# A change to a kernel

A Trainium2 kernel in raw Bass. Each change is traced through the code before it is run; then its result is given, and at the end why.

## The inputs

From the reference program:

~~~python
D_MODEL = 1024
BATCH = 1
SEQ = 256
DEPTH = 2
DEC_BATCH = 8
DEC_SEQ = 4
PAST_LEN = 2048
PAGE_SIZE = 128
D_MIX = 2 * D_MODEL
D_POOL = D_MIX // 4
POOL_WINDOWS = (2, 4, 8, 16)
POOL_GROUPS = len(POOL_WINDOWS)
POOL_GROUP = D_POOL // POOL_GROUPS
POOL_BUF = max(POOL_WINDOWS) - 1
D_SSM = D_MIX - D_POOL
HEAD_DIM = 64
N_HEADS = D_SSM // HEAD_DIM
N_GROUPS = 4
HEADS_PER_GROUP = N_HEADS // N_GROUPS
D_STATE = 128
CONV_W = 4
CHUNK = 128
D_XBC = D_SSM + 2 * N_GROUPS * D_STATE
D_IN_PROJ = D_POOL + D_SSM + D_XBC + N_HEADS
D_FF = 2816
N_EXPERTS = 8
TOP_K = 2
D_FF_EXPERT = 2816
N_DENSE = (DEPTH + 1) // 2
N_MOE = DEPTH // 2
ALPHA = (2.0 * DEPTH) ** 0.25
BETA = (8.0 * DEPTH) ** -0.25
LN_EPS = 1e-5
RMS_EPS = 1e-6
kernel_name = "pool_ssd_hybrid_decode_step"
~~~

The reference program's inputs, by name, type and shape:

~~~text
x_prompt: float32 [1, 256, 1024]
x_sample: float32 [8, 4, 1024]
state_pool: float32 [2, 8, 15, 512]
state_conv: float32 [2, 8, 3, 2560]
state_ssm: float32 [2, 8, 24, 64, 128]
w_in: float32 [2, 1024, 4632]
conv_w: float32 [2, 4, 2560]
conv_b: float32 [2, 2560]
dt_bias: float32 [2, 24]
A_log: float32 [2, 24]
D_skip: float32 [2, 24]
ssm_norm_w: float32 [2, 1536]
pool_w: float32 [2, 4, 128, 128]
pool_scale: float32 [2, 512]
w_out: float32 [2, 2048, 1024]
ln1_g: float32 [2, 1024]
ln1_b: float32 [2, 1024]
ln2_g: float32 [2, 1024]
ln2_b: float32 [2, 1024]
ffn_w_gate: float32 [1, 1024, 2816]
ffn_w_up: float32 [1, 1024, 2816]
ffn_w_down: float32 [1, 2816, 1024]
router_w: float32 [1, 1024, 8]
router_b: float32 [1, 8]
moe_w_gate: float32 [1, 8, 1024, 2816]
moe_w_up: float32 [1, 8, 1024, 2816]
moe_w_down: float32 [1, 8, 2816, 1024]
~~~

## The kernel

This version passes the check below. Parts that the changes do not touch are left out, as marked.

~~~python
from contextlib import ExitStack
import numpy as np
import concourse.bass as bass
from concourse import mybir
F32 = mybir.dt.float32
F32R = mybir.dt.float32r
I32 = mybir.dt.int32
ALU = mybir.AluOpType
ACT = mybir.ActivationFunctionType
AX = mybir.AxisListType
P = 128
D = 1024
SEQ = 256
NB, DL = 8, 4
NS = NB * DL
T = SEQ + NS
KD = D // P
D_POOL, D_SSM, N_STATE, N_GRP, NH, HD = 512, 1536, 128, 4, 24, 64
D_XBC = D_SSM + 2 * N_GRP * N_STATE
D_IN = D_POOL + D_SSM + D_XBC + NH
CW = 4
HIST = CW - 1
PB = 15
WINDOWS = (2, 4, 8, 16)
D_FF = 2816
NE = 8
DEPTH = 2
ALPHA = (2.0 * DEPTH) ** 0.25
LN_EPS, RMS_EPS = 1e-5, 1e-6
XT = D_XBC // P
ST = D_SSM // P
GT = ST // N_GRP
MT = (D_POOL + D_SSM) // P
FT = D_FF // P
HG = NH // N_GRP
CSEG = HIST + DL
CLINE = HIST + SEQ + NB * CSEG + 1
CS0 = HIST + SEQ
COUT = CLINE - 1 - HIST
PSEG = PB + DL
PLINE = PB + SEQ + NB * PSEG
PS0 = PB + SEQ
UNIT = 2048
RING = 3
AHEAD = 2
FFN_SET = 3 * [0, 1, 0] + [1, 0]
U_WIN, U_WOUT, U_GU, U_DN = 18, 8, 22, 11
L_BASE = (0, U_WIN + U_WOUT + U_GU + U_DN)
TILE_BANKS = 6
SCAT = (0, 1, 2, 3, 4, 7)
U_MOE = L_BASE[1] + U_WIN + U_WOUT
FCH = [(c * 512, min(512, D_FF - c * 512)) for c in range(6)]
def expert_units():
    out = []
    def down(c):
        f0, w = FCH[c]
        if w == 512:
            out.extend([("d", c, 0), ("d", c, 1)])
        else:
            out.append(("d", c, 2))
    for c, (f0, w) in enumerate(FCH):
        for kind in "gu":
            if w == 512:
                out.extend([(kind, c, 0), (kind, c, 1)])
            else:
                out.append((kind, c, 2))
        if c:
            down(c - 1)
    down(len(FCH) - 1)
    return out
EXPERT = expert_units()
U_EXP = len(EXPERT)
assert U_EXP % RING == 0
C_ID, C_TRI, C_TRI2, C_ONES, C_BLK2, C_STRI, C_IOTA = (i * P for i in range(7))
C_REV = 7 * P
C_INVC = C_REV + NE
C_BM = C_INVC + 4 * 16
C_VAL = C_BM + NB
C_N = C_VAL + 3
# ... lines 80 to 97 left out
R_CW, R_CB, R_NW, R_PS, R_A = 0, CW * XT, CW * XT + XT, CW * XT + XT + ST, CW * XT + XT + ST + N_GRP
R_L1G, R_L1B, R_L2G, R_L2B, R_B = 0, KD, 2 * KD, 3 * KD, 4 * KD
class Unit:
    def __init__(self, k, it=0, per=0):
        assert per % RING == 0
        self.slot = k % RING
        self.n = k + per * it if per else k
        self.round = k // RING + (per // RING) * it if per else k // RING
    @property
    def multiplied(self):
        return self.n + RING + 1
class Count:
    def __init__(self, sem):
        self.sem, self.n, self.it, self.per = sem, 0, 0, 0
    def value(self):
        return self.n + self.per * self.it if self.per else self.n
    def loop(self, it, per, times):
        return _Loop(self, it, per, times)
class _Loop:
    def __init__(self, count, it, per, times):
        self.c, self.new, self.times = count, (it, per), times
    def __enter__(self):
        c = self.c
        self.start = c.n
        c.it, c.per = self.new
        return c
    def __exit__(self, *error):
        c = self.c
        if error[0] is None:
            assert c.n - self.start == self.new[1], (c.n - self.start, self.new[1])
        c.n = self.start + self.new[1] * self.times
        c.it, c.per = 0, 0
class Order:
    def __init__(self, engine, sem):
        self.engine, self.own, self.last = engine, Count(sem), None
    def did(self, ins, event=None):
        c = event or self.own
        ins.then_inc(c.sem, 1)
        c.n += 1
        self.last = c
        return ins
    def sync(self):
        self.engine.wait_ge(self.last.sem, self.last.value())
def trunk(nc, x_prompt, x_sample, state_pool, state_conv, state_ssm, w_in, conv_w, conv_b, dt_bias, A_log, D_skip,
# ... lines 142 to 144 left out
    with ExitStack() as ctx:
        base = -(-nc.sbuf_base // 64) * 64
        end = nc.sbuf_usable_end
        def at(name, shape, offset, dt=F32):
            size = 4 * int(np.prod(shape[1:]))
            assert offset % 32 == 0, name
            assert base + offset + size <= end, (name, base + offset + size, end)
            return nc.alloc_sbuf_tensor_at(name, shape, dt, offset=base + offset)
        sems = {}
        def sem(name):
            if name not in sems:
                sems[name] = ctx.enter_context(nc.semaphore(name))
            return sems[name]
        class Memory:
            def __init__(self, o):
                self.o = o
            def take(self, name, shape, dt=F32):
                t = at(name, shape, self.o, dt)
                self.o += -(-4 * int(np.prod(shape[1:])) // 32) * 32
                return t
# ... lines 165 to 194 left out
        zer = m.take("zer", [P, T], F32R)
        arena = m.o
        def ar(o):
            return Memory(arena + o)
# ... lines 199 to 252 left out
        xtokh = m.take("xtokh", [P, 3, D], F32R)
        xtokl = m.take("xtokl", [P, 3, D], F32R)
        acc = m.take("acc", [P, 3, D])
        xgh = m.take("xgh", [P, KD, P], F32R)
        xgl = m.take("xgl", [P, KD, P], F32R)
        pick = m.take("pick", [P, 3, P], F32R)
        back = m.take("back", [P, 3 * P], F32R)
        gsl = [m.take(f"gsl{i}", [P, 512]) for i in range(2)]
        hex_ = [m.take(f"hex{i}", [P, 512]) for i in range(2)]
        assert True
        hTh = [m.take(f"hTh{i}", [P, 4, P], F32R) for i in range(2)]
        hTl = [m.take(f"hTl{i}", [P, 4, P], F32R) for i in range(2)]
        yf = m.take("yf", [P, D])
        yh = m.take("yh", [P, D], F32R)
        yl = m.take("yl", [P, D], F32R)
        gbc = m.take("gbc", [P, D])
        bbc = m.take("bbc", [P, D])
        gslot = m.take("gslot", [P, 8])
        rt = {n: m.take("rt_" + n, [P, 3, NE]) for n in ("lg", "c1", "oh1", "lg2", "c2", "oh2", "G", "M", "t")}
        posm = m.take("posm", [P, 3, NE])
        r3 = {n: m.take("r3_" + n, [P, 8]) for n in ("v1", "r1", "v2", "r2", "d", "e", "g1", "g2", "st0", "st1", "mv", "rs")}
        cnti = m.take("cnti", [P, 8], I32)
        stat = m.take("stat", [P, 12])
        bank = [ctx.enter_context(nc.psum_tensor(f"bank{i}", [P, 512], F32)) for i in range(8)]
# ... lines 277 to 282 left out
        iota = cst[:, C_IOTA:C_IOTA + P]
        def csamples(line, k0=0, n=DL):
            return line.rearrange("p (b k) -> p b k", k=CSEG)[:, :, k0:k0 + n]
        def by_sample(ap):
            return ap.rearrange("p (b k) -> p b k", k=DL)
# ... lines 288 to 290 left out
        used = sem("used")
        def split_hi(act, u):
            act.wait_ge(landed[u.slot], 16 * u.round + 16)
            act.wait_ge(used, u.n + 1)
            nc.scalar.copy(hi[u.slot][:, :], raw[u.slot][:, :]).then_inc(hi_done, 1)
        def split_lo(dve, u):
            dve.wait_ge(hi_done, u.n + 1)
            nc.vector.tensor_tensor(lo[u.slot][:, :], raw[u.slot][:, :], hi[u.slot][:, :].bitcast(F32),
                                    ALU.subtract).then_inc(split_done, 1)
        def three(out, wh, wl, mh, ml, start, stop):
            nc.tensor.matmul(out, wh, mh, start=start, stop=False, skip_group_check=True)
            nc.tensor.matmul(out, wh, ml, start=False, stop=False, skip_group_check=True)
            return nc.tensor.matmul(out, wl, mh, start=False, stop=stop, skip_group_check=True)
        def three_t(out, xh_, xl_, wh, wl, start, stop):
            nc.tensor.matmul(out, xh_, wh, start=start, stop=False, skip_group_check=True)
            nc.tensor.matmul(out, xl_, wh, start=False, stop=False, skip_group_check=True)
            return nc.tensor.matmul(out, xh_, wl, start=False, stop=stop, skip_group_check=True)
        def zero(out, n, m_=P):
            nc.tensor.matmul(out, zer[:, 0:m_], zer[:, 0:n], start=True, stop=False, skip_group_check=True)
        def add(out, a, b, stop=False):
            return nc.tensor.matmul(out, a, b, start=False, stop=stop, skip_group_check=True)
        def view(t, w):
            return t[:, :].rearrange("p (k c) -> p k c", c=w)
# ... lines 314 to 321 left out
        XCOL = D_POOL + D_SSM
        NL = 3 + DEPTH * 12 + 3
# ... lines 324 to 328 left out
            def first(out, src):
                nonlocal loads
                sp.dma_start(out, src).then_inc(q, 16)
                loads += 1
# ... lines 333 to 351 left out
            def load(u, w, src):
                sp.wait_ge(split_done, u.n + 1)
                sp.dma_start(view(raw[u.slot], w), src).then_inc(landed[u.slot], 16)
# ... lines 355 to 420 left out
        def tile_out(l, n):
            return TILE_BANKS + 2 * U_WIN * l + n
# ... lines 423 to 445 left out
                pool.wait_ge(sem("tile_out"), tile_out(l, XT))
# ... lines 447 to 452 left out
                pool.wait_ge(sem("tile_out"), tile_out(l, XT + N_GRP))
# ... lines 454 to 512 left out
        def _(act):
            A = nc.scalar
            ev = Order(act, sem("act_did"))
            C = {}
            def did(ins, name=None):
                if name is None:
                    return ev.did(ins)
                if name not in C:
                    C[name] = Count(sem(name))
                return ev.did(ins, C[name])
            for name, n in (("tile_out", TILE_BANKS), ("yf_done", 2)):
                A.sem_inc(sem(name), n)
                C[name] = Count(sem(name))
                C[name].n = n
# ... lines 527 to 540 left out
            for l in range(DEPTH):
# ... lines 542 to 557 left out
                def conv_in(u, j, c):
                    act.wait_ge(used, u.multiplied)
                    for h in range(2):
                        o = bank[2 * j + h]
                        cc = bass.ds(c + h, 1)
                        did(A.copy(xpad[:, cc, HIST:HIST + SEQ], o[:, 0:SEQ]))
                        did(A.copy(xpad[:, cc, CS0:CS0 + NB * CSEG].rearrange(
                            "p a (b k) -> p (a b) k", k=CSEG)[:, :, HIST:CSEG], by_sample(o[:, SEQ:T])), "tile_out")
                with act.Fori(0, 3) as i:
                    with C["tile_out"].loop(i, 6, 3), ev.own.loop(i, 6, 3):
# ... lines 568 to 580 left out
                                   by_sample(o[:, SEQ:T])), "tile_out")
                with act.Fori(0, 2) as i:
                    with C["tile_out"].loop(i, 6, 2):
# ... lines 584 to 588 left out
                                                 ACT.Silu), "tile_out")
# ... lines 590 to 660 left out
                def norm(v):
                    act.wait_ge(sem("ln_cent"), v + 1)
                    for h in range(2):
                        did(A.activation(lsq[:, 4 * h:4 * h + 4, :], res[:, 4 * h:4 * h + 4, :], ACT.Square), "ln_sq")
                    act.wait_ge(sem("ln_var"), v + 1)
                    did(A.activation(lnt[:, 0, :], lnt[:, 0, :], ACT.Sqrt), "ln_sqrt")
                    off = R_L2B if v % 2 else R_L1B
                    for d in range(KD):
                        act.wait_ge(sem("ln_scaled"), KD * v + d + 1)
                        bias = par_b[l][:, off + d:off + d + 1]
                        did(A.activation(xT[:, d, :], res[:, d, :], ACT.Identity, bias=bias))
                        did(A.activation(xh[:, d, :], res[:, d, :], ACT.Identity, bias=bias), "x_done")
                norm(2 * l)
                b += U_WOUT
                if l == 0:
                    def silus(up, s):
                        act.wait_ge(used, up.n + RING)
                        did(A.activation(sg[s][:, 0, :], bank[4 * s][:, 0:T], ACT.Silu))
                        did(A.activation(sg[s][:, 1, :], bank[4 * s + 1][:, 0:T], ACT.Silu), "silu_done")
                    def upper(s, f, nth):
                        act.wait_ge(sem("hf_done"), nth + 2)
                        did(A.copy(hh[:, f, :], hf[s][:, :, :]), "hh_done")
                    with act.Fori(0, 3) as i:
# ... lines 684 to 708 left out
                    did(A.mul(acc[0:n, a, 512 * h:512 * h + 512], o, ALPHA), "acc_begun")
            act.wait_ge(sem("rt_diff"), 1)
            did(A.activation(r3["e"][:, 0:3], r3["d"][:, 0:3], ACT.Exp), "rt_exp")
            def item(it, b, e, per):
                def unit(j):
                    return Unit(b + j, e, per)
                for h in range(2):
                    act.wait_ge(sem("xg_mm"), 4 * it + h + 1)
                    did(A.copy(xgh[:, 4 * h:4 * h + 4, :], bank[h][:, :].rearrange("p (k s) -> p k s", k=4)),
                        "xgh_done")
                act.wait_ge(sem("back_mm"), 2 * it + 1)
                did(A.copy(back[:, 0:T], bank[4][:, 0:T]), "back_done")
                act.wait_ge(sem("back_mm"), 2 * it + 2)
                did(A.copy(gslot[:, 0:1], bank[7][:, 0:1]), "back_done")
                def turned(c):
                    n = FCH[c][1] // P
                    act.wait_ge(sem("hT_mm"), 6 * it + c + 1)
                    did(A.copy(hTh[c % 2][:, 0:n, :], bank[4][:, 0:P * n].rearrange("p (f s) -> p f s", s=P)),
                        "hTh_done")
                for j in range(U_EXP):
                    split_hi(act, unit(j + AHEAD))
                    kind, c, h = EXPERT[j]
                    if kind == "g" and h:
                        act.wait_ge(used, unit(j).multiplied)
                        w = FCH[c][1]
                        did(A.activation(gsl[c % 2][:, 0:w], bank[c % 2][:, 0:w], ACT.Silu), "gate_done")
                        if c:
                            turned(c - 1)
                    if (kind, c, h) == ("d", 4, 0):
                        turned(5)
                act.wait_ge(used, unit(U_EXP - 1).multiplied)
                for h in range(2):
                    did(A.activation(yf[:, 512 * h:512 * h + 512], bank[5 + h][:, :], ACT.Copy,
                                     scale=gslot[:, 0:1]), "yf_done")
                ev.sync()
                did(A.copy(yh[:, :], yf[:, :]), "yh_done")
            def items(base):
                names = dict(xgh_done=2, back_done=2, hTh_done=6, gate_done=6, yf_done=2, yh_done=1)
                with act.Fori(0, NE) as e:
                    with ExitStack() as loops:
                        for name, per in names.items():
                            loops.enter_context(C.setdefault(name, Count(sem(name))).loop(e, per, NE))
                        item(e + base, U_MOE + base * U_EXP, e, U_EXP)
                ev.sync()
            items(0)
            act.wait_ge(sem("count_ready"), 1)
            over = act.value_load(cnti[0:1, 0:1], min_val=0, max_val=T)
# ... lines 756 to 763 left out
        def _(dve):
            V = nc.vector
            ev = Order(dve, sem("dve_did"))
            C = {}
            def did(ins, name=None):
                if name is None:
                    return ev.did(ins)
                if name not in C:
                    C[name] = Count(sem(name))
                return ev.did(ins, C[name])
            def loop(it, times, **names):
                stack = ExitStack()
                for name, per in names.items():
                    stack.enter_context(C.setdefault(name, Count(sem(name))).loop(it, per, times))
                return stack
            V.sem_inc(split_done, RING)
            for name, n in (("hf_done", 1), ("hl_done", 1), ("acc_added", 6)):
                V.sem_inc(sem(name), n)
                C[name] = Count(sem(name))
                C[name].n = n
# ... lines 784 to 788 left out
            for l in range(DEPTH):
# ... lines 790 to 794 left out
                def conv_tile(c, cc, nth):
                    dve.wait_ge(sem("tile_out"), tile_out(l, nth + 1))
                    did(V.tensor_scalar(conv[:, c, 0:COUT], xpad[:, c, 0:COUT], pa[:, cc(R_CW)], pa[:, cc(R_CB)],
                                        ALU.mult, ALU.add))
                    for k in range(1, CW):
                        ev.sync()
                        did(V.scalar_tensor_tensor(conv[:, c, 0:COUT], xpad[:, c, k:k + COUT],
                                                   pa[:, cc(R_CW + XT * k)], conv[:, c, 0:COUT], ALU.mult, ALU.add),
                            "conv_done" if k == CW - 1 else None)
# ... lines 804 to 818 left out
                dve.wait_ge(sem("tile_out"), tile_out(l, XT + N_GRP))
# ... lines 820 to 994 left out
                    def low(d):
                        dve.wait_ge(sem("x_done"), KD * (v + 1) + d + 1)
                        did(V.tensor_tensor(xl[:, d, :], xT[:, d, :], xh[:, d, :].bitcast(F32), ALU.subtract),
                            "x_ready")
# ... lines 999 to 1006 left out
                    def product(up, s, nth):
                        dve.wait_ge(used, up.multiplied)
                        dve.wait_ge(sem("hl_done"), nth + 1)
                        for h in range(2):
                            did(V.tensor_tensor(hf[s][:, h, :], sg[s][:, h, :], bank[4 * s + 2 + h][:, 0:T],
                                                ALU.mult), "hf_done" if h else None)
                    def lower(s, f, nth):
                        dve.wait_ge(sem("hh_done"), nth + 1)
                        did(V.tensor_tensor(hl[:, f, :], hf[s][:, :, :], hh[:, f, :].bitcast(F32), ALU.subtract),
                            "hl_done")
# ... lines 1017 to 1037 left out
            R = {k: t[:, :, :] for k, t in rt.items()}
            def col(name):
                return r3[name][:, 0:3]
            def wide(name):
                return r3[name][:, 0:3].unsqueeze(2).to_broadcast([P, 3, NE])
# ... lines 1043 to 1072 left out
            did(V.tensor_tensor(R["G"], R["oh2"], wide("g2"), ALU.mult))
            ev.sync()
            did(V.tensor_tensor(R["G"], R["G"], R["t"], ALU.add))
            did(V.tensor_tensor(R["M"], R["oh1"], R["oh2"], ALU.add))
            ev.sync()
            did(V.tensor_tensor(R["M"], R["M"], cst[:, C_VAL:C_VAL + 3].unsqueeze(2).to_broadcast([P, 3, NE]),
                                ALU.mult), "marks_ready")
            dve.wait_ge(sem("pos_mm"), 1)
            did(V.scalar_tensor_tensor(posm[:, :, :], bank[7][:, 0:3 * NE].rearrange("p (a e) -> p a e", a=3), 1.0,
                                       R["M"], ALU.add, ALU.mult))
            did(V.tensor_reduce(r3["r1"][:, 3:4], bank[7][:, 64:64 + NE], AX.X, ALU.max))
            ev.sync()
            did(V.tensor_scalar(posm[:, :, :], posm[:, :, :], -1.0, None, ALU.add))
            did(V.tensor_copy(cnti[:, 0:1], r3["r1"][:, 3:4]), "count_ready")
            for a in range(3):
                n = P if a < 2 else NS
                for h in range(2):
                    dve.wait_ge(sem("xtokh_done"), 2 * a + h + 1)
                    w = slice(512 * h, 512 * h + 512)
                    did(V.tensor_tensor(xtokl[0:n, a, w], bank[2 * a + h][0:n, :], xtokh[0:n, a, w].bitcast(F32),
                                        ALU.subtract), "xtokl_done")
            did(V.memset(back[:, T:3 * P].bitcast(F32), 0.0), "xtokl_done")
            ev.sync()
            def item(it, b, e, per):
                def unit(j):
                    return Unit(b + j, e, per)
                for a in range(3):
                    did(V.tensor_scalar(pick[:, a, :], iota, posm[:, a, bass.ds(e, 1)], None, ALU.is_equal),
                        "pick_ready")
                for h in range(2):
                    dve.wait_ge(sem("xg_mm"), 4 * it + 3 + h)
                    did(V.tensor_copy(xgl[:, 4 * h:4 * h + 4, :], bank[2 + h][:, :].rearrange("p (k s) -> p k s", k=4)),
                        "xgl_done")
                def turned(c):
                    n = FCH[c][1] // P
                    dve.wait_ge(sem("hTh_done"), 6 * it + c + 1)
                    did(V.tensor_tensor(hTl[c % 2][:, 0:n, :], bank[4][:, 0:P * n].rearrange("p (f s) -> p f s", s=P),
                                        hTh[c % 2][:, 0:n, :].bitcast(F32), ALU.subtract), "hTl_done")
                for j in range(U_EXP):
                    split_lo(dve, unit(j + AHEAD))
                    kind, c, h = EXPERT[j]
                    if kind == "g" and h and c:
                        turned(c - 1)
                    if kind == "u" and h:
                        w = FCH[c][1]
                        dve.wait_ge(used, unit(j).multiplied)
                        dve.wait_ge(sem("gate_done"), 6 * it + c + 1)
                        if c >= 2:
                            dve.wait_ge(sem("hT_mm"), 6 * it + c - 1)
                        did(V.tensor_tensor(hex_[c % 2][:, 0:w], gsl[c % 2][:, 0:w], bank[2 + c % 2][:, 0:w],
                                            ALU.mult), "h_ready")
                    if (kind, c, h) == ("d", 4, 0):
                        turned(5)
                dve.wait_ge(sem("yh_done"), it + 1)
                did(V.tensor_tensor(yl[:, :], yf[:, :], yh[:, :].bitcast(F32), ALU.subtract), "yl_done")
                for a in range(3):
                    n = P if a < 2 else NS
                    for h in range(2):
                        dve.wait_ge(sem("scat_mm"), 6 * it + 2 * a + h + 1)
                        w = slice(512 * h, 512 * h + 512)
                        did(V.tensor_tensor(acc[0:n, a, w], acc[0:n, a, w], bank[SCAT[2 * a + h]][0:n, :], ALU.add),
                            "acc_added")
                ev.sync()
            def items(base):
                with dve.Fori(0, NE) as e:
                    with loop(e, NE, pick_ready=3, xgl_done=2, hTl_done=6, h_ready=6, yl_done=1, acc_added=6):
                        item(e + base, U_MOE + base * U_EXP, e, U_EXP)
            dve.wait_ge(sem("acc_begun"), 6)
            items(0)
            over = dve.value_load(cnti[0:1, 0:1], min_val=0, max_val=T)
            with dve.If(over > P):
                for r in range(2):
                    did(V.tensor_scalar(posm[:, :, :], posm[:, :, :], -float(P), None, ALU.add), "posm_next")
                    ev.sync()
                    items(NE * (r + 1))
            dve.wait_ge(sem("ln_bc"), 32)
            for a in range(3):
                n = P if a < 2 else NS
# ... lines 1151 to 1168 left out
        def _(pe):
            M = nc.tensor
            def mm(out, a, b_, start=True, stop=True):
                return M.matmul(out, a, b_, start=start, stop=stop, skip_group_check=True)
            def turn(out, in_, k=P):
                return M.transpose(out, in_, ident[0:k, 0:k])
            M.sem_inc(used, RING)
# ... lines 1176 to 1187 left out
            for l in range(DEPTH):
# ... lines 1189 to 1199 left out
                def columns(u, j, free):
                    pe.wait_ge(split_done, u.n + RING + 1)
                    free()
                    for h in range(2):
                        for k in range(KD):
                            wh = view(hi[u.slot], 256)[:, k, P * h:P * h + P]
                            wl = view(lo[u.slot], 256)[:, k, P * h:P * h + P]
                            last = three(bank[j + h][:, 0:T], wh, wl, xh[:, k, :], xl[:, k, :], k == 0, k == KD - 1)
                    last.then_inc(used, 1)
# ... lines 1209 to 1211 left out
                                lambda: pe.wait_ge(sem("tile_out"), tile_out(l, 6 * i + 2 * j - 4)))
# ... lines 1213 to 1220 left out
                pe.wait_ge(sem("tile_out"), tile_out(l, 2 * U_WIN))
# ... lines 1222 to 1278 left out
                    def sums(g):
                        if g >= 2:
                            pe.wait_ge(sem("seg_ready"), 4 * q + g - 1)
                        for x in range(HG):
                            o = bank[2 * (g % 2) + x // 4][:, n * (x % 4):n * (x % 4) + n]
                            s_ = selc[:, HG * g + x:HG * g + x + 1].to_broadcast([NH, P])
                            mm(o, s_, cumTh[:, w], True, False)
                            last = mm(o, s_, cumTl[:, w], False, True)
                        last.then_inc(sem("bc_mm"), 1)
                    def inside(g):
                        k = 4 * q + g
                        pe.wait_ge(sem("decay_masked"), k + 1)
                        pe.wait_ge(sem("y_diag"), k)
                        for x in range(HG):
                            h = HG * g + x
                            last = mm(bank[5][HD * (x % 2):HD * (x % 2) + HD, n * (x // 2):n * (x // 2) + n],
                                      xdt[0:n, HD * h:HD * h + HD], dec[g % 2][0:n, x, 0:n])
                        last.then_inc(sem("ydiag_mm"), 1)
# ... lines 1297 to 1346 left out
                def rows(u, mh, ml, k0, start, stop):
                    pe.wait_ge(split_done, u.n + RING + 1)
                    for kk in range(2):
                        for d in range(KD):
                            wh = view(hi[u.slot], D)[:, kk, P * d:P * d + P]
                            wl = view(lo[u.slot], D)[:, kk, P * d:P * d + P]
                            kx = bass.ds(k0 + kk, 1) if not isinstance(k0, int) else slice(k0 + kk, k0 + kk + 1)
                            last = three(bank[d][:, 0:T], wh, wl, mh[:, kx, :], ml[:, kx, :],
                                         start and kk == 0, stop and kk == 1)
                    last.then_inc(used, 1)
# ... lines 1357 to 1362 left out
                def norm(v):
                    for d in range(KD):
                        pe.wait_ge(sem("ln_res"), KD * v + d + 1)
                        last = mm(bank[0][:, 0:T], ones, res[:, d, :], d == 0, d == KD - 1)
                    last.then_inc(sem("ln_mean"), 1)
                    for d in range(KD):
                        pe.wait_ge(sem("ln_sq"), 2 * v + d // 4 + 1)
                        last = mm(bank[1][:, 0:T], ones, lsq[:, d, :], d == 0, d == KD - 1)
                    last.then_inc(sem("ln_varmm"), 1)
                    pe.wait_ge(sem("x_ready"), KD * (v + 2))
                norm(2 * l)
                if l == 0:
                    def pair(un, s, need):
                        pe.wait_ge(sem("hf_done"), need)
                        for x in range(2):
                            columns(un(x), 4 * s + 2 * x, lambda: None)
# ... lines 1379 to 1383 left out
                    b += U_GU
                    pe.wait_ge(sem("hl_done"), 12)
                    for d in range(KD):
                        zero(bank[d][:, 0:T], T)
# ... lines 1388 to 1414 left out
            last.then_inc(sem("pos_mm"), 1)
            pe.wait_ge(sem("xtokl_done"), 7)
            pe.wait_ge(sem("acc_begun"), 6)
            pe.wait_ge(sem("count_ready"), 1)
            def item(it, b, e, per):
                def unit(j):
                    return Unit(b + j, e, per)
                pe.wait_ge(sem("pick_ready"), 3 * it + 3)
                pe.wait_ge(sem("acc_added"), 6 * it + 6)
                for half, x in enumerate((xtokh, xtokl)):
                    for h in range(2):
                        for k in range(4 * h, 4 * h + 4):
                            for a in range(3):
                                n = P if a < 2 else NS
                                last = mm(bank[2 * half + h][:, P * (k % 4):P * (k % 4) + P],
                                          x[0:n, a, P * k:P * k + P], pick[0:n, a, :], a == 0, a == 2)
                        last.then_inc(sem("xg_mm"), 1)
                for a in range(3):
                    n = P if a < 2 else NS
                    last = turn(bank[4][:, P * a:P * a + n], pick[0:n, a, :].bitcast(F32), n)
                last.then_inc(sem("back_mm"), 1)
                for a in range(3):
                    last = mm(bank[7][:, 0:1], pick[:, a, :].bitcast(F32), rt["G"][:, a, bass.ds(e, 1)], a == 0,
                              a == 2)
                last.then_inc(sem("back_mm"), 1)
                pe.wait_ge(sem("xgh_done"), 2 * it + 2)
                pe.wait_ge(sem("xgl_done"), 2 * it + 2)
                def turns(c):
                    pe.wait_ge(sem("h_ready"), 6 * it + c + 1)
                    if c:
                        pe.wait_ge(sem("hTl_done"), 6 * it + c)
                    else:
                        pe.wait_ge(sem("back_done"), 2 * it + 2)
                    for f in range(FCH[c][1] // P):
                        last = turn(bank[4][:, P * f:P * f + P], hex_[c % 2][:, P * f:P * f + P])
                    last.then_inc(sem("hT_mm"), 1)
                for j in range(U_EXP):
# ... lines 1452 to 1455 left out
                    if kind in "gu":
                        if kind == "g" and c >= 2 and h != 1:
                            pe.wait_ge(sem("h_ready"), 6 * it + c - 1)
                        o = bank[c % 2 + (0 if kind == "g" else 2)][:, 0:w]
                        ks = range(4 * h, 4 * h + 4) if h < 2 else range(KD)
# ... lines 1461 to 1463 left out
                    else:
                        if h != 1:
                            pe.wait_ge(sem("hTl_done"), 6 * it + c + 1)
                        if c == 0 and h == 0:
                            pe.wait_ge(sem("yf_done"), 2 * it + 2)
                        nf = w // P
                        for y_ in ((h,) if h < 2 else (0, 1)):
                            vw = 512 if h < 2 else D
                            x0 = 0 if h < 2 else 512 * y_
                            for f in range(nf):
                                last = three_t(bank[5 + y_][:, :], hTh[c % 2][:, f, :], hTl[c % 2][:, f, :],
                                               view(hi[u.slot], vw)[:, f, x0:x0 + 512],
                                               view(lo[u.slot], vw)[:, f, x0:x0 + 512],
                                               c == 0 and f == 0, c == 5 and f == nf - 1)
                    last.then_inc(used, 1)
                    if kind == "g" and h and c:
                        turns(c - 1)
                    if (kind, c, h) == ("d", 4, 0):
                        turns(5)
                pe.wait_ge(sem("yl_done"), it + 1)
                for a in range(3):
                    for h in range(2):
                        o = bank[SCAT[2 * a + h]]
                        w = slice(512 * h, 512 * h + 512)
                        mm(o[:, :], back[:, P * a:P * a + P], yh[:, w], True, False)
                        mm(o[:, :], back[:, P * a:P * a + P], yl[:, w], False, True).then_inc(sem("scat_mm"), 1)
            def items(base):
                with pe.Fori(0, NE) as e:
                    item(e + base, U_MOE + base * U_EXP, e, U_EXP)
            items(0)
            over = pe.value_load(cnti[0:1, 0:1], min_val=0, max_val=T)
            with pe.If(over > P):
                for r in range(2):
                    items(NE * (r + 1))
_INS = ['x_prompt', 'x_sample', 'state_pool', 'state_conv', 'state_ssm', 'w_in', 'conv_w', 'conv_b', 'dt_bias',
        'A_log', 'D_skip', 'ssm_norm_w', 'pool_w', 'pool_scale', 'w_out', 'ln1_g', 'ln1_b', 'ln2_g', 'ln2_b',
        'ffn_w_gate', 'ffn_w_up', 'ffn_w_down', 'router_w', 'router_b', 'moe_w_gate', 'moe_w_up', 'moe_w_down']
_OUTS = [(1, SEQ, D), (NB, DL, D), (DEPTH, 1, PB, D_POOL), (DEPTH, 1, HIST, D_XBC), (DEPTH, 1, NH, HD, N_STATE),
         (DEPTH, NB, PB, D_POOL), (DEPTH, NB, HIST, D_XBC), (DEPTH, NB, NH, HD, N_STATE)]
def kernel(**inputs):
# ... lines 1504 to 1507 left out
    for name in _INS + ["consts"]:
        a = shape_constants() if name == "consts" else np.ascontiguousarray(inputs[name])
        arrays[f"in_{name}_dram"] = a
        args.append(nc.dram_tensor(f"in_{name}_dram", a.shape, mybir.dt.from_np(a.dtype), kind="ExternalInput").ap())
    for i, shape in enumerate(_OUTS):
        args.append(nc.dram_tensor(f"out_{i}_dram", shape, F32, kind="ExternalOutput").ap())
# ... lines 1514 to 1517 left out
~~~

## The check

Each version is built for the chip and then run in the instruction-level simulator with its race detector on. The run must end, and the outputs must be finite and agree with the reference within bounds. A version can fail by a data race, a semaphore race, a deadlock, NaN or inf, wrong values, a read of memory that it has not written, or a refusal by the build. The simulator fills memory that was never written with NaN and refuses most reads of bytes that still belong to an earlier tile.

## Change 1, to the kernel above

~~~diff
--- before.py
+++ after.py
@@ -47,7 +47,7 @@
 U_WIN, U_WOUT, U_GU, U_DN = 18, 8, 22, 11
 L_BASE = (0, U_WIN + U_WOUT + U_GU + U_DN)
 TILE_BANKS = 6
-SCAT = (0, 1, 2, 3, 4, 7)
+TAIL = (7, 1, 3, 4, 7, 1)
 U_MOE = L_BASE[1] + U_WIN + U_WOUT
 FCH = [(c * 512, min(512, D_FF - c * 512)) for c in range(6)]
 def expert_units():
@@ -70,6 +70,11 @@
     return out
 EXPERT = expert_units()
 U_EXP = len(EXPERT)
+J_OUT = 1
+J_SCATTER = 2
+J_BACK = 10
+J_PICK = 12
+J_GATHER = EXPERT.index(("u", 5, 2))
 assert U_EXP % RING == 0
 C_ID, C_TRI, C_TRI2, C_ONES, C_BLK2, C_STRI, C_IOTA = (i * P for i in range(7))
 C_REV = 7 * P
@@ -259,17 +264,15 @@
         back = m.take("back", [P, 3 * P], F32R)
         gsl = [m.take(f"gsl{i}", [P, 512]) for i in range(2)]
         hex_ = [m.take(f"hex{i}", [P, 512]) for i in range(2)]
-        assert True
         hTh = [m.take(f"hTh{i}", [P, 4, P], F32R) for i in range(2)]
         hTl = [m.take(f"hTl{i}", [P, 4, P], F32R) for i in range(2)]
-        yf = m.take("yf", [P, D])
         yh = m.take("yh", [P, D], F32R)
         yl = m.take("yl", [P, D], F32R)
         gbc = m.take("gbc", [P, D])
         bbc = m.take("bbc", [P, D])
         gslot = m.take("gslot", [P, 8])
         rt = {n: m.take("rt_" + n, [P, 3, NE]) for n in ("lg", "c1", "oh1", "lg2", "c2", "oh2", "G", "M", "t")}
-        posm = m.take("posm", [P, 3, NE])
+        posm = m.take("posm", [P, 3, NE + 1])
         r3 = {n: m.take("r3_" + n, [P, 8]) for n in ("v1", "r1", "v2", "r2", "d", "e", "g1", "g2", "st0", "st1", "mv", "rs")}
         cnti = m.take("cnti", [P, 8], I32)
         stat = m.take("stat", [P, 12])
@@ -520,7 +523,7 @@
                 if name not in C:
                     C[name] = Count(sem(name))
                 return ev.did(ins, C[name])
-            for name, n in (("tile_out", TILE_BANKS), ("yf_done", 2)):
+            for name, n in (("tile_out", TILE_BANKS),):
                 A.sem_inc(sem(name), n)
                 C[name] = Count(sem(name))
                 C[name].n = n
@@ -709,17 +712,19 @@
                     did(A.mul(acc[0:n, a, 512 * h:512 * h + 512], o, ALPHA), "acc_begun")
             act.wait_ge(sem("rt_diff"), 1)
             did(A.activation(r3["e"][:, 0:3], r3["d"][:, 0:3], ACT.Exp), "rt_exp")
+            def gathered(it):
+                for h in range(2):
+                    act.wait_ge(sem("xg_mm"), 2 * it + h + 1)
+                    did(A.copy(xgh[:, 4 * h:4 * h + 4, :], bank[2 * h][:, :].rearrange("p (k s) -> p k s", k=4)),
+                        "xgh_done")
+            def outputs(last):
+                act.wait_ge(used, last)
+                for h in range(2):
+                    did(A.activation(yh[:, 512 * h:512 * h + 512], bank[5 + h][:, :], ACT.Copy,
+                                     scale=gslot[:, 0:1]), "yh_done")
             def item(it, b, e, per):
                 def unit(j):
                     return Unit(b + j, e, per)
-                for h in range(2):
-                    act.wait_ge(sem("xg_mm"), 4 * it + h + 1)
-                    did(A.copy(xgh[:, 4 * h:4 * h + 4, :], bank[h][:, :].rearrange("p (k s) -> p k s", k=4)),
-                        "xgh_done")
-                act.wait_ge(sem("back_mm"), 2 * it + 1)
-                did(A.copy(back[:, 0:T], bank[4][:, 0:T]), "back_done")
-                act.wait_ge(sem("back_mm"), 2 * it + 2)
-                did(A.copy(gslot[:, 0:1], bank[7][:, 0:1]), "back_done")
                 def turned(c):
                     n = FCH[c][1] // P
                     act.wait_ge(sem("hT_mm"), 6 * it + c + 1)
@@ -728,28 +733,31 @@
                 for j in range(U_EXP):
                     split_hi(act, unit(j + AHEAD))
                     kind, c, h = EXPERT[j]
+                    if j == J_OUT:
+                        outputs(unit(0).multiplied)
                     if kind == "g" and h:
                         act.wait_ge(used, unit(j).multiplied)
                         w = FCH[c][1]
                         did(A.activation(gsl[c % 2][:, 0:w], bank[c % 2][:, 0:w], ACT.Silu), "gate_done")
                         if c:
                             turned(c - 1)
+                    if j == J_BACK:
+                        act.wait_ge(sem("back_mm"), it + 1)
+                        did(A.copy(back[:, 0:T], bank[7][:, 0:T]))
+                        did(A.copy(gslot[:, 0:1], bank[7][:, T:T + 1]), "back_done")
+                    if j == J_GATHER + 1:
+                        gathered(it + 1)
                     if (kind, c, h) == ("d", 4, 0):
                         turned(5)
-                act.wait_ge(used, unit(U_EXP - 1).multiplied)
-                for h in range(2):
-                    did(A.activation(yf[:, 512 * h:512 * h + 512], bank[5 + h][:, :], ACT.Copy,
-                                     scale=gslot[:, 0:1]), "yf_done")
-                ev.sync()
-                did(A.copy(yh[:, :], yf[:, :]), "yh_done")
             def items(base):
-                names = dict(xgh_done=2, back_done=2, hTh_done=6, gate_done=6, yf_done=2, yh_done=1)
+                names = dict(xgh_done=2, back_done=1, hTh_done=6, gate_done=6, yh_done=2)
                 with act.Fori(0, NE) as e:
-                    with ExitStack() as loops:
+                    with ev.own.loop(e, 1, NE), ExitStack() as loops:
                         for name, per in names.items():
                             loops.enter_context(C.setdefault(name, Count(sem(name))).loop(e, per, NE))
                         item(e + base, U_MOE + base * U_EXP, e, U_EXP)
-                ev.sync()
+                outputs(Unit(U_MOE + (base + NE) * U_EXP - 1).multiplied)
+            gathered(0)
             items(0)
             act.wait_ge(sem("count_ready"), 1)
             over = act.value_load(cnti[0:1, 0:1], min_val=0, max_val=T)
@@ -777,7 +785,7 @@
                     stack.enter_context(C.setdefault(name, Count(sem(name))).loop(it, per, times))
                 return stack
             V.sem_inc(split_done, RING)
-            for name, n in (("hf_done", 1), ("hl_done", 1), ("acc_added", 6)):
+            for name, n in (("hf_done", 1), ("hl_done", 1), ("acc_added", 1)):
                 V.sem_inc(sem(name), n)
                 C[name] = Count(sem(name))
                 C[name].n = n
@@ -1078,11 +1086,13 @@
             did(V.tensor_tensor(R["M"], R["M"], cst[:, C_VAL:C_VAL + 3].unsqueeze(2).to_broadcast([P, 3, NE]),
                                 ALU.mult), "marks_ready")
             dve.wait_ge(sem("pos_mm"), 1)
-            did(V.scalar_tensor_tensor(posm[:, :, :], bank[7][:, 0:3 * NE].rearrange("p (a e) -> p a e", a=3), 1.0,
+            did(V.scalar_tensor_tensor(posm[:, :, 0:NE], bank[7][:, 0:3 * NE].rearrange("p (a e) -> p a e", a=3), 1.0,
                                        R["M"], ALU.add, ALU.mult))
             did(V.tensor_reduce(r3["r1"][:, 3:4], bank[7][:, 64:64 + NE], AX.X, ALU.max))
             ev.sync()
-            did(V.tensor_scalar(posm[:, :, :], posm[:, :, :], -1.0, None, ALU.add))
+            did(V.tensor_scalar(posm[:, :, NE:NE + 1], posm[:, :, 0:1], -1.0 - P, None, ALU.add))
+            ev.sync()
+            did(V.tensor_scalar(posm[:, :, 0:NE], posm[:, :, 0:NE], -1.0, None, ALU.add))
             did(V.tensor_copy(cnti[:, 0:1], r3["r1"][:, 3:4]), "count_ready")
             for a in range(3):
                 n = P if a < 2 else NS
@@ -1091,18 +1101,32 @@
                     w = slice(512 * h, 512 * h + 512)
                     did(V.tensor_tensor(xtokl[0:n, a, w], bank[2 * a + h][0:n, :], xtokh[0:n, a, w].bitcast(F32),
                                         ALU.subtract), "xtokl_done")
-            did(V.memset(back[:, T:3 * P].bitcast(F32), 0.0), "xtokl_done")
+            did(V.memset(gslot[:, :], 0.0))
+            did(V.memset(back[:, :].bitcast(F32), 0.0), "xtokl_done")
             ev.sync()
-            def item(it, b, e, per):
+            def choose(e):
+                for a in range(3):
+                    did(V.tensor_scalar(pick[:, a, :], iota, posm[:, a, e], None, ALU.is_equal), "pick_ready")
+            def gathered(it):
+                for h in range(2):
+                    dve.wait_ge(sem("xgh_done"), 2 * it + h + 1)
+                    did(V.tensor_tensor(xgl[:, 4 * h:4 * h + 4, :], bank[2 * h][:, :].rearrange("p (k s) -> p k s", k=4),
+                                        xgh[:, 4 * h:4 * h + 4, :].bitcast(F32), ALU.subtract), "xgl_done")
+            def outputs(s):
+                for h in range(2):
+                    dve.wait_ge(sem("yh_done"), 2 * s + h + 1)
+                    w = slice(512 * h, 512 * h + 512)
+                    did(V.scalar_tensor_tensor(yl[:, w], bank[5 + h][:, :], gslot[:, 0:1], yh[:, w].bitcast(F32),
+                                               ALU.mult, ALU.subtract), "yl_done")
+            def scattered(s, r, o):
+                a, h = r // 2, r % 2
+                n = P if a < 2 else NS
+                w = slice(512 * h, 512 * h + 512)
+                dve.wait_ge(sem("scat_mm"), 6 * s + r + 1)
+                did(V.tensor_tensor(acc[0:n, a, w], acc[0:n, a, w], o[0:n, :], ALU.add), "acc_added")
+            def item(it, s, b, e, per):
                 def unit(j):
                     return Unit(b + j, e, per)
-                for a in range(3):
-                    did(V.tensor_scalar(pick[:, a, :], iota, posm[:, a, bass.ds(e, 1)], None, ALU.is_equal),
-                        "pick_ready")
-                for h in range(2):
-                    dve.wait_ge(sem("xg_mm"), 4 * it + 3 + h)
-                    did(V.tensor_copy(xgl[:, 4 * h:4 * h + 4, :], bank[2 + h][:, :].rearrange("p (k s) -> p k s", k=4)),
-                        "xgl_done")
                 def turned(c):
                     n = FCH[c][1] // P
                     dve.wait_ge(sem("hTh_done"), 6 * it + c + 1)
@@ -1111,6 +1135,13 @@
                 for j in range(U_EXP):
                     split_lo(dve, unit(j + AHEAD))
                     kind, c, h = EXPERT[j]
+                    if j == J_OUT:
+                        outputs(s)
+                    if j == J_PICK:
+                        dve.wait_ge(sem("back_mm"), it + 1)
+                        choose(bass.ds(e + 1, 1))
+                    if j == J_GATHER + 1:
+                        gathered(it + 1)
                     if kind == "g" and h and c:
                         turned(c - 1)
                     if kind == "u" and h:
@@ -1123,28 +1154,27 @@
                                             ALU.mult), "h_ready")
                     if (kind, c, h) == ("d", 4, 0):
                         turned(5)
-                dve.wait_ge(sem("yh_done"), it + 1)
-                did(V.tensor_tensor(yl[:, :], yf[:, :], yh[:, :].bitcast(F32), ALU.subtract), "yl_done")
-                for a in range(3):
-                    n = P if a < 2 else NS
-                    for h in range(2):
-                        dve.wait_ge(sem("scat_mm"), 6 * it + 2 * a + h + 1)
-                        w = slice(512 * h, 512 * h + 512)
-                        did(V.tensor_tensor(acc[0:n, a, w], acc[0:n, a, w], bank[SCAT[2 * a + h]][0:n, :], ALU.add),
-                            "acc_added")
-                ev.sync()
-            def items(base):
+                    if J_SCATTER <= j < J_SCATTER + 6:
+                        scattered(s, j - J_SCATTER, bank[7])
+            def items(base, r):
                 with dve.Fori(0, NE) as e:
-                    with loop(e, NE, pick_ready=3, xgl_done=2, hTl_done=6, h_ready=6, yl_done=1, acc_added=6):
-                        item(e + base, U_MOE + base * U_EXP, e, U_EXP)
+                    with loop(e, NE, pick_ready=3, xgl_done=2, hTl_done=6, h_ready=6, yl_done=2, acc_added=6):
+                        item(e + base, e + base + r, U_MOE + base * U_EXP, e, U_EXP)
+                s = base + NE + r
+                outputs(s)
+                for k in range(6):
+                    scattered(s, k, bank[TAIL[k]])
+                ev.sync()
+            choose(slice(0, 1))
+            gathered(0)
             dve.wait_ge(sem("acc_begun"), 6)
-            items(0)
+            items(0, 0)
             over = dve.value_load(cnti[0:1, 0:1], min_val=0, max_val=T)
             with dve.If(over > P):
                 for r in range(2):
-                    did(V.tensor_scalar(posm[:, :, :], posm[:, :, :], -float(P), None, ALU.add), "posm_next")
+                    did(V.tensor_scalar(posm[:, :, :], posm[:, :, :], -float(P), None, ALU.add))
                     ev.sync()
-                    items(NE * (r + 1))
+                    items(NE * (r + 1), r + 1)
             dve.wait_ge(sem("ln_bc"), 32)
             for a in range(3):
                 n = P if a < 2 else NS
@@ -1416,35 +1446,34 @@
             pe.wait_ge(sem("xtokl_done"), 7)
             pe.wait_ge(sem("acc_begun"), 6)
             pe.wait_ge(sem("count_ready"), 1)
-            def item(it, b, e, per):
+            def gather(it):
+                pe.wait_ge(sem("pick_ready"), 3 * it + 3)
+                for h in range(2):
+                    for k in range(4 * h, 4 * h + 4):
+                        for a in range(3):
+                            n = P if a < 2 else NS
+                            for x in (xtokh, xtokl):
+                                last = mm(bank[2 * h][:, P * (k % 4):P * (k % 4) + P], x[0:n, a, P * k:P * k + P],
+                                          pick[0:n, a, :], a == 0 and x is xtokh, a == 2 and x is xtokl)
+                    last.then_inc(sem("xg_mm"), 1)
+            def scatter(s, r, o):
+                a, h = r // 2, r % 2
+                w = slice(512 * h, 512 * h + 512)
+                mm(o[:, :], back[:, P * a:P * a + P], yh[:, w], True, False)
+                mm(o[:, :], back[:, P * a:P * a + P], yl[:, w], False, True).then_inc(sem("scat_mm"), 1)
+            def clear_outputs():
+                for h in range(2):
+                    for w in range(2):
+                        mm(bank[5 + h][:, 256 * w:256 * w + 256], zer[:, 0:P], zer[:, 0:256])
+            def item(it, s, b, e, per):
                 def unit(j):
                     return Unit(b + j, e, per)
-                pe.wait_ge(sem("pick_ready"), 3 * it + 3)
-                pe.wait_ge(sem("acc_added"), 6 * it + 6)
-                for half, x in enumerate((xtokh, xtokl)):
-                    for h in range(2):
-                        for k in range(4 * h, 4 * h + 4):
-                            for a in range(3):
-                                n = P if a < 2 else NS
-                                last = mm(bank[2 * half + h][:, P * (k % 4):P * (k % 4) + P],
-                                          x[0:n, a, P * k:P * k + P], pick[0:n, a, :], a == 0, a == 2)
-                        last.then_inc(sem("xg_mm"), 1)
-                for a in range(3):
-                    n = P if a < 2 else NS
-                    last = turn(bank[4][:, P * a:P * a + n], pick[0:n, a, :].bitcast(F32), n)
-                last.then_inc(sem("back_mm"), 1)
-                for a in range(3):
-                    last = mm(bank[7][:, 0:1], pick[:, a, :].bitcast(F32), rt["G"][:, a, bass.ds(e, 1)], a == 0,
-                              a == 2)
-                last.then_inc(sem("back_mm"), 1)
                 pe.wait_ge(sem("xgh_done"), 2 * it + 2)
                 pe.wait_ge(sem("xgl_done"), 2 * it + 2)
                 def turns(c):
                     pe.wait_ge(sem("h_ready"), 6 * it + c + 1)
                     if c:
                         pe.wait_ge(sem("hTl_done"), 6 * it + c)
-                    else:
-                        pe.wait_ge(sem("back_done"), 2 * it + 2)
                     for f in range(FCH[c][1] // P):
                         last = turn(bank[4][:, P * f:P * f + P], hex_[c % 2][:, P * f:P * f + P])
                     last.then_inc(sem("hT_mm"), 1)
@@ -1464,8 +1493,6 @@
                     else:
                         if h != 1:
                             pe.wait_ge(sem("hTl_done"), 6 * it + c + 1)
-                        if c == 0 and h == 0:
-                            pe.wait_ge(sem("yf_done"), 2 * it + 2)
                         nf = w // P
                         for y_ in ((h,) if h < 2 else (0, 1)):
                             vw = 512 if h < 2 else D
@@ -1480,21 +1507,40 @@
                         turns(c - 1)
                     if (kind, c, h) == ("d", 4, 0):
                         turns(5)
-                pe.wait_ge(sem("yl_done"), it + 1)
-                for a in range(3):
-                    for h in range(2):
-                        o = bank[SCAT[2 * a + h]]
-                        w = slice(512 * h, 512 * h + 512)
-                        mm(o[:, :], back[:, P * a:P * a + P], yh[:, w], True, False)
-                        mm(o[:, :], back[:, P * a:P * a + P], yl[:, w], False, True).then_inc(sem("scat_mm"), 1)
-            def items(base):
+                    if J_SCATTER <= j < J_SCATTER + 6:
+                        r = j - J_SCATTER
+                        if r == 0:
+                            pe.wait_ge(sem("yl_done"), 2 * s + 2)
+                        pe.wait_ge(sem("acc_added"), 6 * s + r + 1)
+                        scatter(s, r, bank[7])
+                    if j == J_BACK:
+                        pe.wait_ge(sem("acc_added"), 6 * s + 7)
+                        for a in range(3):
+                            n = P if a < 2 else NS
+                            turn(bank[7][:, P * a:P * a + n], pick[0:n, a, :].bitcast(F32), n)
+                        for a in range(3):
+                            last = mm(bank[7][:, T:T + 1], pick[:, a, :].bitcast(F32), rt["G"][:, a, bass.ds(e, 1)],
+                                      a == 0, a == 2)
+                        last.then_inc(sem("back_mm"), 1)
+                    if j == J_GATHER:
+                        pe.wait_ge(sem("h_ready"), 6 * it + 5)
+                        gather(it + 1)
+            def items(base, r):
                 with pe.Fori(0, NE) as e:
-                    item(e + base, U_MOE + base * U_EXP, e, U_EXP)
-            items(0)
+                    item(e + base, e + base + r, U_MOE + base * U_EXP, e, U_EXP)
+                s = base + NE + r
+                pe.wait_ge(sem("yl_done"), 2 * s + 2)
+                for k in range(6):
+                    pe.wait_ge(sem("acc_added"), 6 * s + max(k - 4, -1) + 2)
+                    scatter(s, k, bank[TAIL[k]])
+            gather(0)
+            clear_outputs()
+            items(0, 0)
             over = pe.value_load(cnti[0:1, 0:1], min_val=0, max_val=T)
             with pe.If(over > P):
                 for r in range(2):
-                    items(NE * (r + 1))
+                    clear_outputs()
+                    items(NE * (r + 1), r + 1)
 _INS = ['x_prompt', 'x_sample', 'state_pool', 'state_conv', 'state_ssm', 'w_in', 'conv_w', 'conv_b', 'dt_bias',
         'A_log', 'D_skip', 'ssm_norm_w', 'pool_w', 'pool_scale', 'w_out', 'ln1_g', 'ln1_b', 'ln2_g', 'ln2_b',
         'ffn_w_gate', 'ffn_w_up', 'ffn_w_down', 'router_w', 'router_b', 'moe_w_gate', 'moe_w_up', 'moe_w_down']
~~~

### Trace

1. The hunks in order.
- `SCAT` becomes `TAIL = (7, 1, 3, 4, 7, 1)`. New `J_*` constants set positions in the expert loop.
- `yf` goes, and `posm` grows from 8 to 9 columns.
- ACT: the `yf_done` preset goes. `gathered` reads banks 0 and 2. `outputs` writes `yh` from banks 5 and 6. The `back`/`gslot` copy moves to bank 7.
- DVE: the `acc_added` preset goes from 6 to 1. Column 8 of `posm` is written, and `gslot` and all of `back` are memset. `choose`, `gathered`, `outputs` and `scattered` are new.
- PE: `gather`, `scatter` and `clear_outputs` are new. The waits on `back_done` and `yf_done` go, and a tail follows each loop.

2. Positions. `EXPERT` runs: c=0 at 0-3; c=1 at 4-7; d0 at 8,9; c=2 at 10-13; d1 14,15; c=3 16-19; d2 20,21; c=4 22-25; d3 26,27; g5 at 28, u5 at 29; d4 30,31; d5 32. So `U_EXP` is 33 and `J_GATHER` is 29. Scatters sit at 2 to 7, back at 10, pick at 12, and the gather readers at 30.

3. Indices. `s = e + base + r` gives 0..7 in the first loop and 8 in its tail. Round two runs 9..16, tail 17. `it` runs 0..7, then 8..15. No value is skipped or repeated.

4. `acc_added`. Preset 1, six per s. Scatter r waits `6 * s + r + 1`: for s=0, r=0 that is 1, met at once; r=1 needs 2, after the first add. At j=10, `6 * s + 7` needs all six. At s=8 the tail waits 49, 49, 49, 49, 50, 51: its fifth scatter needs bank 7 emptied by the first add, and its sixth needs bank 1 emptied by the second. The numbers match the reuse in `TAIL`.

5. Can the gather overwrite live PSUM? At j=29 it waits `h_ready` 6it+5, the c=4 product, which followed `gate_done` 6it+5. Those were the last readers of banks 0 and 2, while c=5 uses banks 1 and 3. The next item waits `xgh_done` and `xgl_done` at 2it+2 before unit 0 overwrites bank 0. `gathered(0)` supplies the first two, and each item two more.

6. Can `xgh`/`xgl` be overwritten while units read them? Unit 29 is the last reader and precedes the gather on PE. ACT waits `xg_mm`, and DVE waits `xgh_done`. The Trainium skill's TensorE page states matmuls complete in program order, so `xg_mm` covers unit 29.

7. `pick`. Item it's transposes and gate matmul read it at j=10 and raise `back_mm` to it+1. DVE waits for that at j=12 and then runs `choose(e + 1)`. The gather for it+1 waits `pick_ready` 3(it+1)+3: the initial `choose` gives 3, and each item three more.

8. Column 8. It is taken before the -1, as posm0 - 1 - 128, so it holds the final posm0 minus 128, expert 0's numbers for the next round. At e=7, `ds(8, 1)` lies inside nine columns. The round's -128 over all columns prepares column 8 for the following round. Syncs separate its source read from the in-place update.

9. First item's output. At e=0 of the first loop, `clear_outputs` zeros banks 5 and 6, and `gslot` and `back` are zero, so `yh`, `yl` and the scatter add 0. PE saw `xtokl_done` 7 after the memsets, and ACT waits `used` for unit 0, which PE issues later. In later rounds `gslot` is old but the banks are zero again; the tail's `yl_done` wait precedes the clear. `zer` columns 0:256 lie within T=288.

10. Do d0 matmuls overwrite bank 5 early without `yf_done`? PE waited `yl_done` 2s+2 at j=2. DVE's `yl` followed both `yh_done` events, so both readers of each bank are finished before j=8.

11. Nobody printed waits on `back_done`. Does `back`, `gslot` or bank 7 race? ACT's copies at j=10 precede its later `gate_done` and `yh_done` in a strict FIFO. PE's next scatter waits `yl_done`, which waited `yh_done`, so `back` and bank 7 are ordered. ACT's own read of `gslot` next item follows a chain: `gate_done` to DVE, `h_ready` to PE, `used` to ACT. DVE reads `gslot` after `yh_done`. The reverse hazard closes too: bank 7 is rewritten at j=10 only after `acc_added` 6s+7, past the old readers of `gslot` and `back`.

12. Taking a later event to cover an earlier instruction is how `conv_in` and its consumers already work: the first copy signals only `own`, and the consumers wait `tile_out`. ACT and DVE are strict FIFO by the Trainium skill's TensorE page, and the copies here stand in that relation.

13. `acc` read-modify-write loses its per-item sync. Between adds of s and s+1, DVE waits `back_mm` at j=12, which PE raised after `acc_added` 6s+7. The tail ends in `ev.sync`: 1 + 48 + 6 = 55 on the first round, the real value.

14. Bank 4 loses its `back_done` wait in `turns(0)`. Item it-1's d5 waited `hTl_done` 6it, the last reader. After a tail, scatter r=0 at j=2 waits for every tail add before `turns(0)` at j=5; gate 1 into bank 1 at j=4 and up 1 into bank 3 at j=6 also come later.

15. Deadlock? ACT j=10 needs `back_mm`, needing unit 10 (split at j=8) and DVE's add at j=7. That add needs PE's scatter at j=7, after unit 7. DVE j=1 needs `yh_done`, which needs unit 0 only. ACT j=30 needs units through 29 and the gather, which needs DVE j=12 and j=25. No cycle appears.

16. Loop assertions. ACT: `own` 1, `xgh_done` 2, `back_done` 1, `hTh_done` 6, `gate_done` 6, `yh_done` 2. DVE: 3, 2, 6, 6, 2, 6. All match their declarations.

17. Legality and arithmetic. Each new DVE instruction has at most one PSUM tensor input. The six-matmul group per k sums hi and lo picks, and its start clears bits only after earlier groups in the bank finished. The start at column 288 of bank 7 leaves the transposed data. The expert loop's SBUF tensors shrink by about 4 KiB.

18. Left-out lines 756-763 (ACT's tail) and 1452-1455 are not guessed at; ACT's `items(base)` keeps its signature.

19. The riskiest access is ACT's `gslot` read with no direct wait on its own write. `act.wait_ge(used, last)` closes it through the later `gate_done`. No fault was found, so a pass is forecast.

Verdict before the run: it passes the check (chance of passing: 87 in 100).

### Result

The version deadlocked.

~~~text
DeadlockException: Deadlock detected!
simulate(): machine quiescent with 20 timeline(s) still parked — deadlock:
  core 0 I-12944: parked on SemWait { wait: SyncWait { sync_type: semaphore, id: 97, ant_name: Some("barrier_Pool_Activation_PE_DVE_SP_release"), wait_mode: sem_ge_imm, wait_value: Some(1), wait_reg: None }, receive_overhead_ns: 12 }
  core 0 I-12950: parked on SemWait { wait: SyncWait { sync_type: semaphore, id: 96, ant_name: Some("barrier_Pool_Activation_PE_DVE_SP_gather"), wait_mode: sem_ge_imm, wait_value: Some(4), wait_reg: None }, receive_overhead_ns: 8 }
  core 0 I-1336: parked on SemWait { wait: SyncWait { sync_type: semaphore, id: 108, ant_name: Some("out_ready"), wait_mode: sem_ge_imm, wait_value: Some(1), wait_reg: None }, receive_overhead_ns: 0 }
  core 0 I-3924: parked on SemWait { wait: SyncWait { sync_type: semaphore, id: 195, ant_name: Some("fin_var"), wait_mode: sem_ge_imm, wait_value: Some(1), wait_reg: None }, receive_overhead_ns: 8 }
  core 0 I-6895: parked on SemWait { wait: SyncWait { sync_type: semaphore, id: 197, ant_name: Some("dve_did"), wait_mode: sem_ge_imm, wait_value: Some(475), wait_reg: None }, receive_overhead_ns: 7 }
[cut]
~~~

## Trying a fix

The message, cut after five lines, parks I-6895 on `dve_did` at 475; I-3924 waits for `fin_var`. `dve_did` is the count `ev.own` of DVE. The change dropped the name `"posm_next"` from the -128 instruction inside `dve.If(over > P)`, so building that body for two rounds adds 2 to `own`. If at most 128 tokens choose each expert, the body is skipped and the semaphore stays 2 behind, so a later own sync, likely in the left-out normalisation, never ends. A repair must keep conditional events off `own`; restoring the name does that. ACT has the same slip: the unnamed `back` copy and `ev.own.loop(e, 1, NE)` add 16 if its left-out tail, likely, calls `items` twice under an If. Counting that copy in `back_done`, two per item, mends it.

~~~diff
--- before.py
+++ after.py
@@ -744,5 +744,5 @@
                     if j == J_BACK:
                         act.wait_ge(sem("back_mm"), it + 1)
-                        did(A.copy(back[:, 0:T], bank[7][:, 0:T]))
+                        did(A.copy(back[:, 0:T], bank[7][:, 0:T]), "back_done")
                         did(A.copy(gslot[:, 0:1], bank[7][:, T:T + 1]), "back_done")
                     if j == J_GATHER + 1:
@@ -751,7 +751,7 @@
                         turned(5)
             def items(base):
-                names = dict(xgh_done=2, back_done=1, hTh_done=6, gate_done=6, yh_done=2)
+                names = dict(xgh_done=2, back_done=2, hTh_done=6, gate_done=6, yh_done=2)
                 with act.Fori(0, NE) as e:
-                    with ev.own.loop(e, 1, NE), ExitStack() as loops:
+                    with ExitStack() as loops:
                         for name, per in names.items():
                             loops.enter_context(C.setdefault(name, Count(sem(name))).loop(e, per, NE))
@@ -1173,5 +1173,5 @@
             with dve.If(over > P):
                 for r in range(2):
-                    did(V.tensor_scalar(posm[:, :, :], posm[:, :, :], -float(P), None, ALU.add))
+                    did(V.tensor_scalar(posm[:, :, :], posm[:, :, :], -float(P), None, ALU.add), "posm_next")
                     ev.sync()
                     items(NE * (r + 1), r + 1)
~~~

With the branch skipped, neither `own` count now runs ahead of its semaphore; with it taken, `posm_next` still serves the sync after the in-place subtraction. The ACT loop assertion sees two `back_done` events, and no printed line waits on that name. The semaphore `posm_next` existed before the change, while `yf_done` is gone. The remaining risk is a race or wrong value that the deadlock hid, chiefly around the new tail and `gslot`; the left-out ACT tail adds some doubt. Chance of passing: 88 in 100.

The patched version passed the check.

The pass confirms that the deadlock is gone, and the run reported no race or wrong value; the patched version was not run on a chip. The patch cures the fault. Its ACT hunks rest on a guess at left-out lines, and no run tested them alone. "A repair must keep conditional events off `own`" is too strong: a repair that raises the own event equally on both paths would also do.

## Why change 1 failed

The rule comes from the code: `If` is decided at run time, while `Count` advances when the program is built. An event raised only inside the branch may therefore not be counted by a wait that also runs when the branch is skipped.

Before the change those increments went to a semaphore of their own, and its one printed wait, the `ev.sync()` after the subtraction, stands inside the same branch. A chip would hang too whenever the branch is skipped; the Trainium skill's page on debugging hangs lists unsatisfiable semaphore waits as a cause.

The trace in hindsight. No step visited the dropped `"posm_next"`; step 1 does not list it. Step 8 treats that subtraction only as data. Step 13 checks the real value of one `ev.sync`, 55, before the `If`, and nothing after it. Step 16 ends "All match their declarations" for ACT's `own` 1. That settles the assertion only: `__exit__` sets `c.n = self.start + self.new[1] * self.times` even where the hardware skips the loop.

Step 15 searched for a cycle of waits; the printed wait on `dve_did` needs no cycle, because no instruction is left that could satisfy it. The printed `did`, `Order.did` and `dve.If(over > P)` showed that the own count could run ahead, with DVE work still following at `ln_bc`.

Step 12 is not where the trace failed. The patched version signals both copies with `back_done`, but no printed line waits on that event, so it too rests on later events of ACT. No run showed a race there.

To carry over. When a change adds, renames or drops the event of an instruction inside a runtime `If`, or in a helper called there, check whether the build-time count it advances is used by a wait after the branch, and work out that wait's value with the branch skipped.
